# A change to a kernel

A Trainium2 kernel in Tile. Each change is traced through the code before it is run; then its result is given, and at the end why.

## The inputs

From the reference program:

~~~python
D_MODEL = 1024
BATCH = 1
SEQ = 256
DEPTH = 2
N_META = 16
BLOCK = 128
PAD = BLOCK - N_META
ROPE_THETA = 10000.0
NORM_EPS = 1e-6
MASK_VALUE = -1e30
MLA_HEADS = 8
MLA_Q_LORA = 256
MLA_KV_LORA = 128
MLA_NOPE = 64
MLA_ROPE = 32
MLA_V = 64
MLA_QK = MLA_NOPE + MLA_ROPE
SB_HEADS = 8
SB_HEAD_DIM = 64
DIFF_HEADS = 4
DIFF_HEAD_DIM = 64
DIFF_V_DIM = 2 * DIFF_HEAD_DIM
N_BRANCHES = 3
MLA_OUT = MLA_HEADS * MLA_V
SB_OUT = SB_HEADS * SB_HEAD_DIM
DIFF_QK = DIFF_HEADS * 2 * DIFF_HEAD_DIM
DIFF_OUT = DIFF_HEADS * DIFF_V_DIM
BRANCH_WIDTH = MLA_OUT + SB_OUT + DIFF_OUT
D_FF = 4 * D_MODEL
IN_SIZES = (MLA_Q_LORA, MLA_KV_LORA, MLA_ROPE,
            SB_OUT, SB_OUT, SB_OUT,
            DIFF_QK, DIFF_QK, DIFF_OUT,
            N_BRANCHES * D_MODEL)
IN_COLS = sum(IN_SIZES)
kernel_name = "hybrid_mla_stickbreak_diffattn_gated"
_drawn_inputs = setup_inputs
def setup_inputs(seed: int = 0) -> dict:
    key = jax.random.key(seed)
    ks = jax.random.split(key, 24)
    f32 = jnp.float32
    def nrm(k, shape, scale):
        return jax.random.normal(k, shape, f32) * scale
    def gain(k, shape):
        return 1.0 + 0.02 * jax.random.normal(k, shape, f32)
    return {
        "x": jax.random.normal(ks[0], (BATCH, SEQ, D_MODEL), f32),
        "meta_tokens": nrm(ks[1], (N_META, D_MODEL), 1.0),
        "ln1_g": gain(ks[2], (DEPTH, D_MODEL)),
        "w_in": nrm(ks[3], (DEPTH, D_MODEL, IN_COLS), D_MODEL ** -0.5),
        "mla_cq_norm_g": gain(ks[4], (DEPTH, MLA_Q_LORA)),
        "mla_ckv_norm_g": gain(ks[5], (DEPTH, MLA_KV_LORA)),
        "mla_w_uq": nrm(ks[6], (DEPTH, MLA_Q_LORA, MLA_HEADS * MLA_QK), MLA_Q_LORA ** -0.5),
        "mla_w_ukv": nrm(ks[7], (DEPTH, MLA_KV_LORA, MLA_HEADS * (MLA_NOPE + MLA_V)), MLA_KV_LORA ** -0.5),
        "mla_q_norm_g": gain(ks[8], (DEPTH, MLA_QK)),
        "mla_k_norm_g": gain(ks[9], (DEPTH, MLA_QK)),
        "diff_q_norm_g": gain(ks[10], (DEPTH, DIFF_HEAD_DIM)),
        "diff_k_norm_g": gain(ks[11], (DEPTH, DIFF_HEAD_DIM)),
        "diff_lambda": nrm(ks[12], (DEPTH, 4, DIFF_HEAD_DIM), 0.1),
        "diff_out_norm_g": gain(ks[13], (DEPTH, DIFF_V_DIM)),
        "gate_b": nrm(ks[14], (DEPTH, N_BRANCHES * D_MODEL), 0.02),
        "w_branch": nrm(ks[15], (DEPTH, BRANCH_WIDTH, D_MODEL), MLA_OUT ** -0.5),
        "w_out": nrm(ks[16], (DEPTH, D_MODEL, D_MODEL), D_MODEL ** -0.5),
        "ln2_g": gain(ks[17], (DEPTH, D_MODEL)),
        "w_ff1": nrm(ks[18], (DEPTH, D_MODEL, D_FF), D_MODEL ** -0.5),
        "w_ff2": nrm(ks[19], (DEPTH, D_FF, D_MODEL), D_FF ** -0.5),
    }
def setup_inputs(seed=0):
    import zlib
    import numpy as np
    out = dict(_drawn_inputs(seed))
    spreads = {}
    factors = {'ln1_g': 2.768,
     'mla_cq_norm_g': 8.0,
     'mla_ckv_norm_g': 8.0,
     'mla_q_norm_g': 8.0,
     'mla_k_norm_g': 8.0,
     'diff_q_norm_g': 5.381,
     'diff_k_norm_g': 6.024,
     'diff_lambda': 3.669,
     'diff_out_norm_g': 5.369,
     'gate_b': 8.0}
    for name, (base, spread) in spreads.items():
        noise = np.random.default_rng([zlib.crc32(name.encode()), seed]).standard_normal(out[name].shape)
        drawn = base * np.exp(spread * noise) if base else spread * noise
        out[name] = __import__('jax').numpy.asarray(drawn.astype(out[name].dtype))
    for name, factor in factors.items():
        out[name] = (out[name] * factor).astype(out[name].dtype)
    return out
~~~

## The kernel

This version passes the check below. Parts that the changes do not touch are left out, as marked.

~~~python
import math
from contextlib import ExitStack
import numpy as np
import concourse.bass as bass
import concourse.tile as tile
from concourse import mybir
from concourse._compat import with_exitstack
F32 = mybir.dt.float32
F32R = mybir.dt.float32r
BF16 = mybir.dt.bfloat16
AF = mybir.ActivationFunctionType
ALU = mybir.AluOpType
AX = mybir.AxisListType
P = 128
DM = 1024
SEQ = 256
NMETA = 16
T = SEQ + NMETA
DEPTH = 2
KD = DM // P
EPS = 1e-6
NEG = -1e30
LOG_EXP_SET = 6
MLA_H, NOPE, ROPE, QK = 8, 64, 32, 96
CH = ((0, 16), (16, 128), (144, 128))
NSLOT = 4 * T
def weight_plan():
    plan = [("cq", 0, 1024), ("cq", 1, 1024), ("ckv", 0, 1024), ("kr", 0, 256)]
    plan += [("sbq", 0, 1024), ("sbk", 0, 1024), ("sbv", 0, 1024)]
    plan += [("uq", 0, 768), ("uq", 1, 768), ("ukv", 0, 1024)]
    for j in range(1, 4):
        plan += [("sbq", j, 1024), ("sbk", j, 1024), ("sbv", j, 1024)]
    for j in range(4):
        plan += [("dq", j, 1024), ("dk", j, 1024), ("dv", j, 1024)]
    plan += [("gate", j, 1024) for j in range(24)]
    for j in range(KD):
        plan += [("wbab", j, 1024), ("wbc", j, 512)]
    plan += [("wo", j, 1024) for j in range(KD)]
    plan += [("ff1", j, 1024) for j in range(32)]
    for j in range(KD):
        plan += [("ff2", 4 * j + i, 1024) for i in range(4)]
    return plan
def dma_groups(first):
# ... lines 44 to 52 left out
    groups.append(cur)
# ... lines 54 to 60 left out
C_N = 864 + 384
@with_exitstack
def hybrid_trunk_kernel(ctx: ExitStack, tc: tile.TileContext, xin, wall, pcol, prow, consts, out):
    nc = tc.nc
# ... lines 65 to 81 stand in the diff
    def load_log_exp(after=()):
        ins = S.add_instruction(
            mybir.InstLoadActFuncSet(
                name=nc.get_next_instruction_name(), engine=S.engine, ins=[], outs=[],
# ... lines 86 to 92 left out
    def table_act(out, in_, func, **kw):
# ... lines 94 to 117 left out
    upper = cpool.tile([P, P], F32R, name="upper")
    V.tensor_copy(upper, ct[:, C_U : C_U + P])
    negones = cpool.tile([P, P], F32R, name="negones")
# ... lines 121 to 123 left out
    def split(dH, dL, src):
        S.copy(dH, src)
        V.tensor_tensor(out=dL, in0=src, in1=f(dH), op=ALU.subtract)
    def mm3(ps, a, b, start, stop):
        aH, aL = a
        bH, bL = b
        PE.matmul(ps, lhsT=aH, rhs=bH, start=start, stop=False)
        PE.matmul(ps, lhsT=aL, rhs=bH, start=False, stop=False)
        PE.matmul(ps, lhsT=aH, rhs=bL, start=False, stop=stop)
# ... lines 133 to 135 left out
        y = pl.tile(shape, F32, tag=f"rs{shape[-1]}" if pool else "row", name="rs_y")
        w = pl.tile(shape, F32, tag=f"rs{shape[-1]}" if pool else "row", name="rs_w")
        table_act(y, ss, AF.Ln, scale=1.0 / n, bias=eps[:np_])
        table_act(y, y, AF.Exp, scale=-0.5)
        S.activation(w, y, AF.Square, scale=math.sqrt(0.5 / n))
        V.scalar_tensor_tensor(out=w, in0=ss, scalar=n * EPS, in1=w, op0=ALU.add, op1=ALU.mult)
        V.scalar_tensor_tensor(out=dst, in0=w, scalar=1.5, in1=y, op0=ALU.subtract, op1=ALU.mult, reverse0=True)
    class Stream:
# ... lines 144 to 155 left out
            rt = raw_p.tile([P, 2048], F32, tag="raw", name="rawt")
# ... lines 157 to 162 left out
        def next(self, name, idx):
            if not self.units:
                self.pull()
            u, rt, o = self.units.pop(0)
            assert u[0] == name and u[1] == idx, (u, name, idx)
            n = u[2]
            h = wh_p.tile([P, 1024], F32R, tag="wh", name="wh")
            lo = wl_p.tile([P, 1024], F32R, tag="wl", name="wl")
            split(h[:, :n], lo[:, :n], rt[:, o : o + n])
            return h, lo
    ws = Stream()
    class NormIn:
# ... lines 175 to 191 left out
                sq = row_p.tile([P, T], F32, tag="row", name="sq")
# ... lines 193 to 195 left out
        def finish(self):
            o = self.off
            ps = ps_t.tile([P, 512], F32, tag="t", name="ps_ss")
            PE.matmul(ps[:, : T - o], lhsT=ones, rhs=self.ss[:, o:], start=True, stop=True)
            self.rstd = st_p.tile([P, T], F32, tag="rstd", name="rstd")
            rsqrt_from_sum(self.rstd[:, o:], ps[:, : T - o], DM, [P, T - o])
    def blocks(w, kc, m=P):
        return w[0][:, kc * m : kc * m + m], w[1][:, kc * m : kc * m + m]
    def proj(h, name, idx, c0, m=P):
        w = ws.next(name, idx)
        ps = ps_acc.tile([P, 512], F32, tag="acc", name="acc")
# ... lines 207 to 221 stand in the diff
        q0 = 0 if l == 0 else NMETA
        NQ = T - q0
        qch = CH[(0 if l == 0 else 1) :]
        last = l == DEPTH - 1
        rstd = h.rstd
# ... lines 227 to 229 left out
        pr = st_p.tile([P, 1, PR_N], F32, tag="pr", name="pr", bufs=1)
        nc.scalar.dma_start(pr, prow[:, l : l + 1, :])
        cgq = st_p.tile([P, 3, 2, 32], F32, tag="cgq", name="cgq", bufs=1)
        cgk = st_p.tile([P, 3, 2, 32], F32, tag="cgk", name="cgk", bufs=1)
        dgq = st_p.tile([P, 3, 2, 64], F32, tag="dgq", name="dgq", bufs=1)
        dgk = st_p.tile([P, 3, 2, 64], F32, tag="dgk", name="dgk", bufs=1)
        for dst, src, o, d in ((cgq, ropeM, PR_QG, 32), (cgk, ropeM, PR_KG, 32), (dgq, ropeD, PR_DQ, 64), (dgk, ropeD, PR_DK, 64)):
            for s in range(2):
                g = pr[:, 0, o + s * d : o + (s + 1) * d].unsqueeze(1).to_broadcast([P, 3, d])
                V.tensor_tensor(out=dst[:, :, s, :], in0=src[:, :, s, :], in1=g, op=ALU.mult)
# ... lines 240 to 242 left out
        V.tensor_tensor(out=ltv, in0=lv[:, :, 0, :], in1=lv[:, :, 1, :], op=ALU.mult)
# ... lines 244 to 246 left out
        V.tensor_tensor(out=le[:, 2:3], in0=le[:, 1:2], in1=le[:, 0:1], op=ALU.subtract)
        V.tensor_scalar(le[:, 3:4], le[:, 2:3], -lam_init, None, op0=ALU.add)
        neglam = le[:, 3:4]
# ... lines 250 to 262 stand in the diff
            sqs = []
            for t in tiles:
                sq = row_p.tile([P, T], F32, tag="row", name="sq")
                S.activation(sq[:, c0:], t[:, c0:], AF.Square)
                sqs.append(sq)
            ps = ps_t.tile([P, 512], F32, tag="t", name="ps_lat")
            for i, sq in enumerate(sqs):
                PE.matmul(ps[:, :m], lhsT=ones, rhs=sq[:, c0:], start=i == 0, stop=i == len(sqs) - 1)
            rs = row_p.tile([P, T], F32, tag="row", name="rs_lat")
            rsqrt_from_sum(rs[:, c0:], ps[:, :m], n, [P, m])
# ... lines 273 to 282 stand in the diff
        norm_latent([cq[:, 0, :], cq[:, 1, :]], q0, 2 * P, [col(PC_CQ), col(PC_CQ + 1)], lnH[:2], lnL[:2])
        def evac_row(ps, c0, name):
            t = row_p.tile([P, T], F32, tag="row", name=name)
            V.tensor_tensor(out=t[:, c0:], in0=ps[:, : T - c0], in1=rstd[:, c0:], op=ALU.mult)
            return t
        def make_v(vT, starts, dup=True):
            ps = ps_t.tile([P, 512], F32, tag="t", name="ps_vt")
# ... lines 290 to 297 stand in the diff
            dst = [t.rearrange("p c (a d) -> p c a d", a=3)[:, :, 0::2, :] for t in vv]
            split(dst[0], dst[1], src)
            return vv
        mla = {}
        def mla_prep():
            uq = [ws.next("uq", 0), ws.next("uq", 1)]
            ukv = ws.next("ukv", 0)
            mla["ukv"] = ukv
            ss = st_p.tile([P, 48], F32, tag="mss", name="mss")
            V.memset(ss, 1.0)
            ssq = ss[:, :24].rearrange("p (c h) -> p c h", c=3)
            ssk = ss[:, 24:].rearrange("p (c h) -> p c h", c=3)
            qr, kr = {}, {}
            ps = ps_t.tile([P, 512], F32, tag="t", name="ps_kr")
            pk = ps[:, :96].rearrange("p (c d) -> p c d", c=3)
            for c, s0 in enumerate((0, 16, 144)):
                PE.transpose(pk[:, c, :], krT[:32, s0 : s0 + P], ident[:32, :32])
            krt = st_p.tile([P, 3, 32], F32, tag="krt", name="krt")
            S.copy(krt, pk)
            ksq = st_p.tile([P, 3, 32], F32, tag="krw", name="ksq")
            S.activation(ksq, pk, AF.Square)
            skr = st_p.tile([P, 3], F32, tag="skr", name="skr")
            V.reduce_sum(skr, ksq, axis=AX.X)
            krr = st_p.tile([P, 3, 32], F32, tag="krr", name="krr")
            kw = st_p.tile([P, 3, 32], F32, tag="krw", name="kw")
            V.tensor_tensor(out=krr, in0=krt, in1=cgk[:, :, 0, :], op=ALU.mult)
# ... lines 324 to 335 stand in the diff
                V.reduce_sum(ssk[:n, c, :], sq[:n].rearrange("p (h d) -> p h d", h=8), axis=AX.X)
                V.tensor_scalar(ssk[:n, c, :], ssk[:n, c, :], skr[:n, c : c + 1], None, op0=ALU.add)
                kr[c] = kv
                yield
# ... lines 340 to 347 stand in the diff
                        mm3(
                            ps[:n, :384],
                            (lnH[k][:, s0 : s0 + n], lnL[k][:, s0 : s0 + n]),
                            (uq[k][0][:, hf * 384 : hf * 384 + 384], uq[k][1][:, hf * 384 : hf * 384 + 384]),
                            k == 0,
                            k == 1,
                        )
                    S.copy(qv[:n, hf * 4 : hf * 4 + 4, :], ps[:n, :384].rearrange("p (h d) -> p h d", h=4))
                    sq = pm_p.tile([P, 512], F32, tag="pm", name="sqq")
                    S.activation(sq[:n, :384], ps[:n, :384], AF.Square)
                    V.reduce_sum(ssq[:n, c, hf * 4 : hf * 4 + 4], sq[:n, :384].rearrange("p (h d) -> p h d", h=4), axis=AX.X)
                qr[c] = qv
                yield
            rs = st_p.tile([P, 48], F32, tag="mrs", name="mrs")
            rsqrt_from_sum(rs, ss, QK, [P, 48], pool=st_p)
            rsq = rs[:, :24].rearrange("p (c h) -> p c h", c=3)
            rsk = rs[:, 24:].rearrange("p (c h) -> p c h", c=3)
            for c, (s0, n) in enumerate(CH):
                kv = kr[c]
                V.tensor_tensor(
                    out=kv[:n, :, 32:], in0=kv[:n, :, 32:], in1=rsk[:n, c, :].unsqueeze(2).to_broadcast([n, 8, 64]), op=ALU.mult
                )
                V.tensor_tensor(
                    out=kv[:n, :, :32],
                    in0=krr[:n, c, :].unsqueeze(1).to_broadcast([n, 8, 32]),
                    in1=rsk[:n, c, :].unsqueeze(2).to_broadcast([n, 8, 32]),
                    op=ALU.mult,
# ... lines 375 to 377 left out
                qv = qr[c]
                V.tensor_tensor(out=qv[:n], in0=qv[:n], in1=rsq[:n, c, :].unsqueeze(2).to_broadcast([n, 8, 96]), op=ALU.mult)
                a = pm_p.tile([P, 512], F32, tag="pm", name="ra")
# ... lines 381 to 388 left out
        def softmax_scores(qa, ka, scale, name):
            ps = ps_s.tile([P, 512], F32, tag="s", name="ps_s")
            regs = [(0, 144, 128, 16 - q0, 272 - 144), (144, 272, 128, 144 - q0, 0)]
            if q0 == 0:
                regs.append((416, 16, 16, 0, 144))
            pm = pm_p.tile([P, 512], F32, tag="pm", name=name)
            st = st_p.tile([P, 16], F32, tag="smx", name="smx", bufs=6)
            if q0 == 0:
                V.memset(st, 1.0)
            for r, (o, nk, nq, qo, mo) in enumerate(regs):
                mm3(
                    ps[:nq, o : o + nk],
                    (qa[0][:, qo : qo + nq], qa[1][:, qo : qo + nq]),
                    (ka[0][:, :nk], ka[1][:, :nk]),
                    True,
                    True,
                )
                V.tensor_tensor_reduce(
                    out=pm[:nq, o : o + nk], in0=ps[:nq, o : o + nk], in1=maskq[:nq, mo : mo + nk], scale=1.0, scalar=-3e38,
                    op0=ALU.add, op1=ALU.max, accum_out=st[:nq, r : r + 1],
                )
            nr = len(regs)
            V.tensor_scalar(st[:, 4 : 4 + nr], st[:, :nr], -scale, None, op0=ALU.mult)
            for r, (o, nk, nq, qo, mo) in enumerate(regs):
                table_act(
                    pm[:nq, o : o + nk], pm[:nq, o : o + nk], AF.Exp, scale=scale, bias=st[:nq, 4 + r : 5 + r],
                    accum_out=st[:nq, 8 + r : 9 + r],
                )
            V.reciprocal(st[:, 12 : 12 + nr], st[:, 8 : 8 + nr])
            return pm, st[:, 12:], regs
        def probs_T(pm):
            p1 = ps_t.tile([P, 512], F32, tag="t", name="ps_p1")
            p0 = ps_t.tile([P, 512], F32, tag="t", name="ps_p0")
            if q0 == 0:
                PE.matmul(p0[:16, :16], lhsT=pm[:16, 416:432], rhs=ident[:16, :16], start=True, stop=True)
            o0 = 16 - q0
            PE.transpose(p1[:, 0:128], pm[:, 16:144], ident)
            PE.transpose(p1[:, 128:256], pm[:, 160:288], ident)
# ... lines 427 to 434 stand in the diff
        def pv_softmax(pv, vsl, pt, first, final):
            hh, ll = pt
            o1, o2 = 16 - q0, 144 - q0
            def prod(c, np_, src, o, n, st, sp):
                vh, vl = vsl(c)
                mm3(pv[:, o : o + n], (vh[:np_], vl[:np_]), (hh[:np_, src : src + n], ll[:np_, src : src + n]), st, sp)
# ... lines 441 to 458 stand in the diff
                        if s0 < c0:
                            continue
                        PE.transpose(ps[:96, s0 - c0 : s0 - c0 + n], src[c][:n, hd, :], ident[:n, :n])
                    gc = pc[:96, l, g : g + 1]
                    S.activation(ht[:96, 2 * i, : T - c0], ps[:96, : T - c0], AF.Copy, scale=gc)
                    V.scalar_tensor_tensor(
# ... lines 465 to 485 stand in the diff
            t = row_p.tile([P, T], F32, tag="row", name="sbq")
            V.scalar_tensor_tensor(out=t[:, q0:], in0=ps[:, :NQ], scalar=0.125, in1=rstd[:, q0:], op0=ALU.mult, op1=ALU.mult)
            split(ht[:, 0, q0:], ht[:, 1, q0:], t[:, q0:])
            yield
            ps = proj(h, "sbk", j, 0)
            t = evac_row(ps, 0, "sbk")
            split(ht[:, 2, :], ht[:, 3, :], t)
            yield
            ps = proj(h, "sbv", j, 0)
            t = evac_row(ps, 0, "sbv")
            sbv[j] = (ht, t)
            yield
        sbv = {}
        def sb_pair(j):
            ht, vT = sbv[j]
            vv = make_v(vT, (0, 128, 144))
# ... lines 502 to 508 stand in the diff
                k = (ht[rows, 2, :], ht[rows, 3, :])
                z = ps_s.tile([P, 512], F32, tag="s", name="ps_z")
                for (k0, o, c0, n) in regs:
                    mm3(z[:, o : o + n], (k[0][:, k0 : k0 + P], k[1][:, k0 : k0 + P]), (q[0][:, c0:], q[1][:, c0:]), o == 0, False)
# ... lines 513 to 547 stand in the diff
            tv = t[:, : 3 * T].rearrange("p (a t) -> p a t", a=3)
            for i, (nm, c0) in enumerate((("dq", q0), ("dk", 0), ("dv", 0))):
                ps = proj(h, nm, j, c0)
                V.tensor_tensor(out=tv[:, i, c0:], in0=ps[:, : T - c0], in1=rstd[:, c0:], op=ALU.mult)
                dfv[j] = tv
                yield
        def df_head(j):
# ... lines 555 to 559 left out
            for i in range(2):
                lo = 1 if (i == 0 and q0) else 0
                ps = ps_t.tile([P, 512], F32, tag="t", name="ps_dt")
# ... lines 563 to 569 stand in the diff
                S.activation(sqv[:, lo:], pv3[:, lo:], AF.Square)
                if lo:
                    V.memset(ss[:, 6 * i : 6 * i + 2], 1.0)
                V.reduce_sum(ss[:, 6 * i + 2 * lo : 6 * i + 6], sq[:, 128 * lo : 384].rearrange("p (c d) -> p c d", d=64), axis=AX.X)
                raw.append((rw, lo))
            yield
            rsqrt_from_sum(rs, ss, 64, [P, 12], pool=st_p)
            ht = v4(big("hd", F32R))
            for i, ((rw, lo), tab, c0) in enumerate(zip(raw, (dgq, dgk), (q0, 0))):
                n = 3 - lo
                r6 = rw[:, lo:].rearrange("p c (m d) -> p c m d", m=2)
                rsb = rs[:, 6 * i + 2 * lo : 6 * i + 6].rearrange("p (c m) -> p c m", m=2).unsqueeze(3).to_broadcast([P, n, 2, 64])
                V.tensor_tensor(out=r6, in0=r6, in1=rsb, op=ALU.mult)
                b = pm_p.tile([P, 512], F32, tag="pm", name="drb")
# ... lines 584 to 586 left out
                V.tensor_tensor(out=bv[:, :, :, :32], in0=r6[:, :, :, 32:], in1=tb(1, 0, 32), op=ALU.mult)
                V.tensor_tensor(out=bv[:, :, :, 32:], in0=r6[:, :, :, :32], in1=tb(1, 32, 64), op=ALU.mult)
                V.tensor_tensor(out=r6, in0=r6, in1=tb(0, 0, 64), op=ALU.mult)
                V.tensor_tensor(out=r6, in0=r6, in1=bv, op=ALU.add)
                ps = ps_t.tile([P, 512], F32, tag="t", name="ps_dT")
                for c in range(lo, 3):
                    s0, m = CH[c]
                    PE.transpose(ps[:, s0 - c0 : s0 - c0 + m], rw[:m, c, :], ident[:m, :m])
                split(ht[:, 2 * i, : T - c0], ht[:, 2 * i + 1, : T - c0], ps[:, : T - c0])
            ps = ps_t.tile([P, 512], F32, tag="t", name="ps_dv")
# ... lines 597 to 603 stand in the diff
            yield
            pms = []
            for m in range(2):
                rows = slice(64 * m, 64 * m + 64)
                pms.append(softmax_scores((ht[rows, 0, :], ht[rows, 1, :]), (ht[rows, 2, :], ht[rows, 3, :]), 0.125, "pmd"))
                yield
            (p1, r1, regs), (p2, r2, _) = pms
            nr = len(regs)
            V.tensor_scalar(r2[:, :nr], r2[:, :nr], neglam, None, op0=ALU.mult)
            for r, (o, nk, nq, qo, mo) in enumerate(regs):
                V.tensor_scalar(p2[:nq, o : o + nk], p2[:nq, o : o + nk], r2[:nq, r : r + 1], None, op0=ALU.mult)
                V.scalar_tensor_tensor(
                    out=p1[:nq, o : o + nk], in0=p1[:nq, o : o + nk], scalar=r1[:nq, r : r + 1], in1=p2[:nq, o : o + nk],
                    op0=ALU.mult, op1=ALU.add,
                )
# ... lines 619 to 625 stand in the diff
            yield
            ps = ps_t.tile([P, 512], F32, tag="t", name="ps_do")
            PE.matmul(ps[:, :NQ], lhsT=ones, rhs=sq[:, :NQ], start=True, stop=True)
            rso = row_p.tile([P, T], F32, tag="row", name="rso")
            rsqrt_from_sum(rso[:, :NQ], ps[:, :NQ], P, [P, NQ])
            on = row_p.tile([P, T], F32, tag="row", name="on")
            V.scalar_tensor_tensor(out=on[:, :NQ], in0=pv[:, :NQ], scalar=dog, in1=rso[:, :NQ], op0=ALU.mult, op1=ALU.mult)
            oH, oL = v4(outs["c"][0]), v4(outs["c"][1])
            split(oH[:, j, :NQ], oL[:, j, :NQ], on[:, :NQ])
            yield
        dogt = st_p.tile([P, 1], F32, tag="dog", name="dog")
        V.tensor_scalar(dogt, col(PC_DO), 1.0 - lam_init, None, op0=ALU.mult)
# ... lines 638 to 647 stand in the diff
                if next(g, "end") == "end":
                    return False
            return True
        def drain(g):
            while run(g):
                pass
# ... lines 654 to 692 stand in the diff
            sig.append(i)
        load_log_exp(sig)
        mg = [(v4(big("mgH", F32R)), v4(big("mgL", F32R))) for _ in range(2)]
        for j in range(KD):
            wab = ws.next("wbab", j)
            wc = ws.next("wbc", j)
            m = row_p.tile([P, T], F32, tag="row", name="mrg")
            for b, (br, w, o) in enumerate((("a", wab, 0), ("b", wab, 4), ("c", wc, 0))):
                ps = ps_acc.tile([P, 512], F32, tag="acc", name="acc")
                oH, oL = v4(outs[br][0]), v4(outs[br][1])
# ... lines 703 to 709 stand in the diff
                    t = row_p.tile([P, T], F32, tag="row", name="mrt")
                    V.tensor_tensor(out=t[:, :NQ], in0=ps[:, :NQ], in1=g, op=ALU.mult)
                    V.tensor_tensor(out=m[:, :NQ], in0=m[:, :NQ], in1=t[:, :NQ], op=ALU.add)
            split(mg[j // 4][0][:, j % 4, :NQ], mg[j // 4][1][:, j % 4, :NQ], m[:, :NQ])
        n2 = NormIn(l, PC_LN2, q0)
        def wo_rhs(k):
            return mg[k // 4][0][:, k % 4, :NQ], mg[k // 4][1][:, k % 4, :NQ]
# ... lines 717 to 750 stand in the diff
            ps = ps_acc.tile([P, 512], F32, tag="acc", name="acc")
            for i in range(4):
# ... lines 753 to 760 stand in the diff
            if last:
                nc.sync.dma_start(out[j], xT[:, j, q0:])
            else:
# ... lines 764 to 766 left out
    for kc in range(KD):
# ... lines 768 to 860 left out
def kernel(**inputs):
# ... lines 862 to 865 left out
    args = [
        nc.dram_tensor(n, a.shape, mybir.dt.from_np(a.dtype), kind="ExternalInput").ap() for n, a in arrays.items()
    ]
    args.append(nc.dram_tensor("out", (KD, P, SEQ), F32, kind="ExternalOutput").ap())
# ... lines 870 to 874 left out
~~~

## The check

Each version is built for the chip and then run in the instruction-level simulator with its race detector on. The run must end, and the outputs must be finite and agree with the reference within bounds. A version can fail by a data race, a semaphore race, a deadlock, NaN or inf, wrong values, a read of memory that it has not written, or a refusal by the build. The simulator fills memory that was never written with NaN and refuses most reads of bytes that still belong to an earlier tile. Tile gives a tile its slot at its first write; tiles of one tag take their slots in the order in which the code first writes them, while other ready work may be reordered; a deadlock over slots is found when the kernel is built. The race detector takes semaphore waits and drains, with what follows from them, as order. Queue order serves between TensorE's matmuls and transposes, except in the row-tile case below; on another engine it does not order a compute instruction's write after an earlier compute instruction's read, whatever the distance. It also counts as data races, when nothing orders them, two engines on one PSUM bank and 32-partition quadrant, reads included; two matmuls from different row tiles of one tiling mode into one bank and quadrant; and two Pool instructions in which different Q7 cores both read or both write the same 16 partitions, the cores being counted from each operand's start partition. A wait on an engine's compute instruction covers its earlier compute instructions. Most reads of SBUF or PSUM bytes last written under another tensor's name are refused, padding included.

## Change 1, to the kernel above

~~~diff
--- before.py
+++ after.py
@@ -65,17 +65,18 @@
     PS = bass.MemoryType.PSUM
     cpool = ctx.enter_context(tc.tile_pool(name="cpool", bufs=1))
     raw_p = ctx.enter_context(tc.tile_pool(name="raw", bufs=3))
-    wh_p = ctx.enter_context(tc.tile_pool(name="wh", bufs=4))
-    wl_p = ctx.enter_context(tc.tile_pool(name="wl", bufs=4))
+    wh_p = ctx.enter_context(tc.tile_pool(name="wh", bufs=3))
+    wl_p = ctx.enter_context(tc.tile_pool(name="wl", bufs=3))
     xg_p = ctx.enter_context(tc.tile_pool(name="xg", bufs=1))
-    big_p = ctx.enter_context(tc.tile_pool(name="big", bufs=17))
+    big_p = ctx.enter_context(tc.tile_pool(name="big", bufs=10))
+    huge_p = ctx.enter_context(tc.tile_pool(name="huge", bufs=3))
+    v_p = ctx.enter_context(tc.tile_pool(name="vp", bufs=2))
     row_p = ctx.enter_context(tc.tile_pool(name="row", bufs=6))
     st_p = ctx.enter_context(tc.tile_pool(name="st", bufs=2))
     pm_p = ctx.enter_context(tc.tile_pool(name="pm", bufs=5))
-    ps_acc = ctx.enter_context(tc.tile_pool(name="ps_acc", bufs=3, space=PS))
-    ps_s = ctx.enter_context(tc.tile_pool(name="ps_s", bufs=2, space=PS))
-    ps_t = ctx.enter_context(tc.tile_pool(name="ps_t", bufs=2, space=PS))
-    ps_v = ctx.enter_context(tc.tile_pool(name="ps_v", bufs=1, space=PS))
+    ps_acc = ctx.enter_context(tc.tile_pool(name="ps_acc", bufs=2, space=PS))
+    ps_s = ctx.enter_context(tc.tile_pool(name="ps_s", bufs=3, space=PS))
+    ps_t = ctx.enter_context(tc.tile_pool(name="ps_t", bufs=3, space=PS))
     V, S, PE, G = nc.vector, nc.scalar, nc.tensor, nc.gpsimd
     NOSYNC = mybir.DependencyInfo(mybir.DependencyClass.NoSync, mybir.DependencyReason.DATA)
     epoch = {"load": None, "users": []}
@@ -207,15 +208,22 @@
         for kc in range(KD):
             mm3(ps[:m, : T - c0], blocks(w, kc, m), (h.H[:, kc, c0:], h.L[:, kc, c0:]), kc == 0, kc == KD - 1)
         return ps
+    def group_banks(n):
+        return [
+            ps_acc.tile([P, 512], F32, tag="acc", name="acc") if i < 2 else ps_s.tile([P, 512], F32, tag="s", name="accs")
+            for i in range(n)
+        ]
     def proj_group(h, names, c0s):
         wl = [ws.next(n, i) for n, i in names]
-        pss = [ps_acc.tile([P, 512], F32, tag="acc", name="acc") for _ in names]
+        pss = group_banks(len(names))
         for kc in range(KD):
             for w, ps, c0 in zip(wl, pss, c0s):
                 mm3(ps[:, : T - c0], blocks(w, kc), (h.H[:, kc, c0:], h.L[:, kc, c0:]), kc == 0, kc == KD - 1)
         return pss
     def big(name, dt=F32):
         return big_p.tile([P, NSLOT], dt, tag="big", name=name)
+    def huge(name, dt=F32):
+        return huge_p.tile([P, 2304], dt, tag="huge", name=name)
     def v4(t, n=T):
         return t[:, : 4 * n].rearrange("p (a t) -> p a t", a=4)
     def layer(l, h):
@@ -250,13 +258,14 @@
         outs = {}
         for b in "abc":
             outs[b] = (big("o%sH" % b, F32R), big("o%sL" % b, F32R))
-        ps_cq0, ps_cq1, ps_ckv = proj_group(h, [("cq", 0), ("cq", 1), ("ckv", 0)], [q0, q0, 0])
+        ps_cq0, ps_cq1 = proj_group(h, [("cq", 0), ("cq", 1)], [q0, q0])
         lat = big("lat")
         cq = lat[:, : 2 * T].rearrange("p (a t) -> p a t", a=2)
         ckv = lat[:, 2 * T : 3 * T]
         krT = lat[:, 3 * T : 4 * T]
         for i, ps in ((0, ps_cq0), (1, ps_cq1)):
             V.tensor_tensor(out=cq[:, i, q0:], in0=ps[:, :NQ], in1=rstd[:, q0:], op=ALU.mult)
+        ps_ckv = proj(h, "ckv", 0, 0)
         V.tensor_tensor(out=ckv, in0=ps_ckv[:, :T], in1=rstd, op=ALU.mult)
         def norm_latent(tiles, c0, n, gcols, dH, dL):
             m = T - c0
@@ -273,10 +282,9 @@
             for t, g, i in zip(tiles, gcols, range(len(tiles))):
                 V.scalar_tensor_tensor(out=t[:, c0:], in0=t[:, c0:], scalar=g, in1=rs[:, c0:], op0=ALU.mult, op1=ALU.mult)
                 split(dH[i][:, c0:], dL[i][:, c0:], t[:, c0:])
-        latn_H = big("latnH", F32R)
-        latn_L = big("latnL", F32R)
-        lnH = [latn_H[:, i * T : (i + 1) * T] for i in range(3)]
-        lnL = [latn_L[:, i * T : (i + 1) * T] for i in range(3)]
+        latn = huge("latn", F32R)
+        lnH = [latn[:, i * T : (i + 1) * T] for i in range(3)]
+        lnL = [latn[:, i * T : (i + 1) * T] for i in range(3, 6)]
         ps_kr = proj(h, "kr", 0, 0, 32)
         V.tensor_tensor(out=krT[:32], in0=ps_kr[:32, :T], in1=rstd[:32], op=ALU.mult)
         norm_latent([ckv], 0, P, [col(PC_CKV)], lnH[2:], lnL[2:])
@@ -290,8 +298,8 @@
             pv = ps[:, :384].rearrange("p (c d) -> p c d", c=3)
             for c, s0 in enumerate(starts):
                 PE.transpose(pv[:, c, :], vT[:, s0 : s0 + P], ident)
-            vt = (big("vH", F32R), big("vL", F32R))
-            vv = [t[:, :576].rearrange("p (c d) -> p c d", c=3) for t in vt]
+            vt = v_p.tile([P, 1152], F32R, tag="v", name="vHL")
+            vv = [vt[:, i * 576 : (i + 1) * 576].rearrange("p (c d) -> p c d", c=3) for i in range(2)]
             src = pv.rearrange("p c (a d) -> p c a d", a=2)
             for t in vv:
                 V.memset(f(t[:, :, 64:128]), 0.0)
@@ -324,12 +332,13 @@
             V.tensor_tensor(out=kw[:, :, :16], in0=krt[:, :, 16:], in1=cgk[:, :, 1, :16], op=ALU.mult)
             V.tensor_tensor(out=kw[:, :, 16:], in0=krt[:, :, :16], in1=cgk[:, :, 1, 16:], op=ALU.mult)
             V.tensor_tensor(out=krr, in0=krr, in1=kw, op=ALU.add)
+            kall = huge("kall").rearrange("p (c h d) -> p c h d", c=3, h=8)
+            qall = huge("qall").rearrange("p (c h d) -> p c h d", c=3, h=8)
             for c, (s0, n) in enumerate(CH):
                 ps = ps_s.tile([P, 512], F32, tag="s", name="ps_uk")
                 mm3(ps[:n, :512], (lnH[2][:, s0 : s0 + n], lnL[2][:, s0 : s0 + n]), (ukv[0][:, :512], ukv[1][:, :512]), True, True)
                 pv = ps[:, :512].rearrange("p (h d) -> p h d", h=8)
-                kt = big("kr%d" % c)
-                kv = kt[:, :768].rearrange("p (h d) -> p h d", h=8)
+                kv = kall[:, c]
                 S.copy(kv[:n, :, 32:], pv[:n])
                 sq = pm_p.tile([P, 512], F32, tag="pm", name="sqk")
                 S.activation(sq[:n], ps[:n, :512], AF.Square)
@@ -340,8 +349,7 @@
             for c, (s0, n) in enumerate(CH):
                 if s0 < q0:
                     continue
-                qt = big("qr%d" % c)
-                qv = qt[:, :768].rearrange("p (h d) -> p h d", h=8)
+                qv = qall[:, c]
                 for hf in range(2):
                     ps = ps_s.tile([P, 512], F32, tag="s", name="ps_uq")
                     for k in range(2):
@@ -427,8 +435,8 @@
             PE.transpose(p1[:, 256:384], pm[:, 288:416], ident)
             PE.transpose(p0[:, o0 : o0 + 128], pm[:, 0:128], ident)
             PE.transpose(p0[:, o0 + 128 : o0 + 256], pm[:, 144:272], ident)
-            hh = pm_p.tile([P, 656], F32R, tag="pt", name="ptH", bufs=2)
-            ll = pm_p.tile([P, 656], F32R, tag="ptl", name="ptL", bufs=2)
+            hh = pm_p.tile([P, 656], F32R, tag="pt", name="ptH", bufs=3)
+            ll = pm_p.tile([P, 656], F32R, tag="ptl", name="ptL", bufs=3)
             split(hh[:, :384], ll[:, :384], p1[:, :384])
             split(hh[:16, 384 : 384 + NQ], ll[:16, 384 : 384 + NQ], p0[:16, :NQ])
             return hh, ll
@@ -441,18 +449,17 @@
             prod(0, 16, 384, 0, NQ, first, False)
             prod(1, P, 0, o1, 256, False, False)
             prod(2, P, 256, o2, 128, False, final)
-        def mla_heads():
+        def mla_pair(j):
             ukv = mla["ukv"]
-            pv = None
-            for hd in range(MLA_H):
-                if hd % 2 == 0:
-                    ps = ps_acc.tile([P, 512], F32, tag="acc", name="ps_vm")
-                    o = 512 + 64 * hd
-                    mm3(ps[:, :T], (ukv[0][:, o : o + P], ukv[1][:, o : o + P]), (lnH[2], lnL[2]), True, True)
-                    vT = row_p.tile([P, T], F32, tag="row", name="vTm")
-                    S.copy(vT, ps[:, :T])
-                    vv = make_v(vT, (0, 16, 144))
+            ps = ps_acc.tile([P, 512], F32, tag="acc", name="ps_vm")
+            o = 512 + P * j
+            mm3(ps[:, :T], (ukv[0][:, o : o + P], ukv[1][:, o : o + P]), (lnH[2], lnL[2]), True, True)
+            vT = row_p.tile([P, T], F32, tag="row", name="vTm")
+            S.copy(vT, ps[:, :T])
+            hts = []
+            for hd in (2 * j, 2 * j + 1):
                 ht = v4(big("hm", F32R))
+                hts.append(ht)
                 for i, (src, g, c0) in enumerate(((mla["q"], PC_QG, q0), (mla["k"], PC_KG, 0))):
                     ps = ps_t.tile([P, 512], F32, tag="t", name="ps_qkT")
                     for c, (s0, n) in enumerate(CH):
@@ -465,21 +472,23 @@
                         out=ht[:96, 2 * i + 1, : T - c0], in0=ps[:96, : T - c0], scalar=gc, in1=f(ht[:96, 2 * i, : T - c0]),
                         op0=ALU.mult, op1=ALU.subtract,
                     )
-                yield
-                pm, rc, regs = softmax_scores((ht[:96, 0, :], ht[:96, 1, :]), (ht[:96, 2, :], ht[:96, 3, :]), QK ** -0.5, "pmm")
+            yield
+            vv = make_v(vT, (0, 16, 144))
+            pms = []
+            for ht in hts:
+                pms.append(softmax_scores((ht[:96, 0, :], ht[:96, 1, :]), (ht[:96, 2, :], ht[:96, 3, :]), QK ** -0.5, "pmm"))
+            for pm, rc, regs in pms:
                 for r, (o, nk, nq, qo, mo) in enumerate(regs):
                     V.tensor_scalar(pm[:nq, o : o + nk], pm[:nq, o : o + nk], rc[:nq, r : r + 1], None, op0=ALU.mult)
-                yield
-                pt = probs_T(pm)
-                yield
-                par = hd % 2
-                if par == 0:
-                    pv = ps_v.tile([P, 512], F32, tag="v", name="pv_m")
-                pv_softmax(pv, lambda c: (vv[0][:, c, 64 * par : 64 * par + P], vv[1][:, c, 64 * par : 64 * par + P]), pt, par == 0, par == 1)
-                if par == 1:
-                    oH, oL = v4(outs["a"][0]), v4(outs["a"][1])
-                    split(oH[:, hd // 2, :NQ], oL[:, hd // 2, :NQ], pv[:, :NQ])
-                yield
+            yield
+            pts = [probs_T(pm) for pm, _, _ in pms]
+            yield
+            pv = ps_t.tile([P, 512], F32, tag="t", name="pv_m")
+            for par in range(2):
+                pv_softmax(pv, lambda c: (vv[0][:, c, 64 * par : 64 * par + P], vv[1][:, c, 64 * par : 64 * par + P]), pts[par], par == 0, par == 1)
+            oH, oL = v4(outs["a"][0]), v4(outs["a"][1])
+            split(oH[:, j, :NQ], oL[:, j, :NQ], pv[:, :NQ])
+            yield
         def sb_proj(j):
             ht = v4(big("hs", F32R))
             ps = proj(h, "sbq", j, q0)
@@ -502,7 +511,7 @@
             NA = T - q0
             regs = ((0, 0, q0, NA), (128, NA, 128, 144), (144, NA + 144, 256, 16))
             W = NA + 160
-            pv = ps_v.tile([P, 512], F32, tag="v", name="pv_s")
+            zs, As = [], []
             for par in range(2):
                 rows = slice(64 * par, 64 * par + 64)
                 q = (ht[rows, 0, :], ht[rows, 1, :])
@@ -513,35 +522,46 @@
                 PE.matmul(z[:, 0 : 128 - q0], lhsT=identb, rhs=maskb[:, q0:128], start=False, stop=False)
                 PE.matmul(z[:, NA : NA + 128], lhsT=identb, rhs=maskb[:, 0:128], start=False, stop=False)
                 PE.matmul(z[:, NA + 144 : NA + 160], lhsT=identb, rhs=maskb[:, 128:144], start=False, stop=True)
+                zs.append(z)
+            for z in zs:
                 e = pm_p.tile([P, 512], F32, tag="pm", name="sbe")
                 S.activation(e[:, :W], z[:, :W], AF.Abs)
                 table_act(e[:, :W], e[:, :W], AF.Exp, scale=-1.0)
                 table_act(e[:, :W], e[:, :W], AF.Ln, bias=1.0)
                 V.scalar_tensor_tensor(out=e[:, :W], in0=z[:, :W], scalar=0.0, in1=e[:, :W], op0=ALU.max, op1=ALU.add)
-                sH = pm_p.tile([P, 656], F32R, tag="pt", name="spH", bufs=2)
-                sL = pm_p.tile([P, 656], F32R, tag="ptl", name="spL", bufs=2)
+                sH = pm_p.tile([P, 656], F32R, tag="pt", name="spH", bufs=3)
+                sL = pm_p.tile([P, 656], F32R, tag="ptl", name="spL", bufs=3)
                 split(sH[:, :W], sL[:, :W], e[:, :W])
-                yield
+                As.append((sH, sL))
+            yield
+            for z, (sH, sL) in zip(zs, As):
                 for s in (sH, sL):
                     lastp = s is sL
-                    PE.matmul(z[:, 0:NA], lhsT=upper, rhs=s[:, 0:NA], start=False, stop=False, skip_group_check=True)
-                    PE.matmul(z[:, 128 - q0 : NA], lhsT=negones, rhs=s[:, NA : NA + 144], start=False, stop=False, skip_group_check=True)
-                    PE.matmul(z[:, 256 - q0 : NA], lhsT=negones, rhs=s[:, NA + 144 : NA + 160], start=False, stop=False, skip_group_check=True)
-                    PE.matmul(z[:, NA : NA + 144], lhsT=upper, rhs=s[:, NA : NA + 144], start=False, stop=False, skip_group_check=True)
-                    PE.matmul(z[:, NA + 128 : NA + 144], lhsT=negones, rhs=s[:, NA + 144 : NA + 160], start=False, stop=False, skip_group_check=True)
-                    PE.matmul(z[:, NA + 144 : NA + 160], lhsT=upper, rhs=s[:, NA + 144 : NA + 160], start=False, stop=lastp, skip_group_check=True)
+                    kw = dict(start=False, skip_group_check=True)
+                    PE.matmul(z[:, 0:NA], lhsT=upper, rhs=s[:, 0:NA], stop=False, **kw)
+                    PE.matmul(z[:, 128 - q0 : NA], lhsT=negones, rhs=s[:, NA : NA + 144], stop=False, **kw)
+                    PE.matmul(z[:, 256 - q0 : NA], lhsT=negones, rhs=s[:, NA + 144 : NA + 160], stop=False, **kw)
+                    PE.matmul(z[:, NA : NA + 144], lhsT=upper, rhs=s[:, NA : NA + 144], stop=False, **kw)
+                    PE.matmul(z[:, NA + 128 : NA + 144], lhsT=negones, rhs=s[:, NA + 144 : NA + 160], stop=False, **kw)
+                    PE.matmul(z[:, NA + 144 : NA + 160], lhsT=upper, rhs=s[:, NA + 144 : NA + 160], stop=lastp, **kw)
+            As = []
+            for z in zs:
                 a = pm_p.tile([P, 512], F32, tag="pm", name="sba")
                 table_act(a[:, :W], z[:, :W], AF.Exp)
-                aH = pm_p.tile([P, 656], F32R, tag="pt", name="saH", bufs=2)
-                aL = pm_p.tile([P, 656], F32R, tag="ptl", name="saL", bufs=2)
+                aH = pm_p.tile([P, 656], F32R, tag="pt", name="saH", bufs=3)
+                aL = pm_p.tile([P, 656], F32R, tag="ptl", name="saL", bufs=3)
                 split(aH[:, :W], aL[:, :W], a[:, :W])
-                yield
+                As.append((aH, aL))
+            yield
+            pv = ps_t.tile([P, 512], F32, tag="t", name="pv_s")
+            for par in range(2):
+                aH, aL = As[par]
                 for c, (k0, o, c0, n) in enumerate(regs):
                     vs = tuple(t[:, c, 64 * par : 64 * par + P] for t in vv)
                     mm3(pv[:, c0 - q0 : NA], vs, (aH[:, o : o + n], aL[:, o : o + n]), par == 0 and c == 0, par == 1 and c == 2)
-                yield
             oH, oL = v4(outs["b"][0]), v4(outs["b"][1])
             split(oH[:, j, :NQ], oL[:, j, :NQ], pv[:, :NQ])
+            yield
         dfv = {}
         def df_proj(j):
             t = big("dqkv")
@@ -563,7 +583,7 @@
                 pv3 = ps[:, :384].rearrange("p (c d) -> p c d", c=3)
                 for c in range(lo, 3):
                     PE.transpose(pv3[:, c, :], tv[:, i, starts[c] : starts[c] + P], ident)
-                rw = big("draw")[:, :384].rearrange("p (c d) -> p c d", c=3)
+                rw = pm_p.tile([P, 512], F32, tag="pm", name="draw")[:, :384].rearrange("p (c d) -> p c d", c=3)
                 S.copy(rw[:, lo:], pv3[:, lo:])
                 sq = pm_p.tile([P, 512], F32, tag="pm", name="dsq")
                 sqv = sq[:, :384].rearrange("p (c d) -> p c d", c=3)
@@ -597,7 +617,7 @@
             pv3 = ps[:, :384].rearrange("p (c d) -> p c d", c=3)
             for c in range(3):
                 PE.transpose(pv3[:, c, :], tv[:, 2, starts[c] : starts[c] + P], ident)
-            vt = big("dv", F32R)
+            vt = v_p.tile([P, 1152], F32R, tag="v", name="dv")
             vH = vt[:, :384].rearrange("p (c d) -> p c d", c=3)
             vL = vt[:, 384:768].rearrange("p (c d) -> p c d", c=3)
             split(vH, vL, pv3)
@@ -619,7 +639,7 @@
             yield
             pt = probs_T(p1)
             yield
-            pv = ps_v.tile([P, 512], F32, tag="v", name="pv_d")
+            pv = ps_t.tile([P, 512], F32, tag="t", name="pv_d")
             pv_softmax(pv, lambda c: (vH[:, c, :], vL[:, c, :]), pt, True, True)
             sq = row_p.tile([P, T], F32, tag="row", name="sqo")
             S.activation(sq[:, :NQ], pv[:, :NQ], AF.Square)
@@ -638,10 +658,10 @@
         dog = dogt[:, 0:1]
         gates = []
         def gate_proj(j):
-            if j % 4 == 0:
-                gates.append(v4(big("gate")))
+            if j % 8 == 0:
+                gates.append(huge("gate")[:, : 8 * T].rearrange("p (a t) -> p a t", a=8))
             ps = proj(h, "gate", j, q0)
-            V.tensor_tensor(out=gates[j // 4][:, j % 4, :NQ], in0=ps[:, :NQ], in1=rstd[:, q0:], op=ALU.mult)
+            V.tensor_tensor(out=gates[j // 8][:, j % 8, :NQ], in0=ps[:, :NQ], in1=rstd[:, q0:], op=ALU.mult)
             yield
         def run(g, n=1):
             for _ in range(n):
@@ -654,39 +674,37 @@
         def chain(*gs):
             for g in gs:
                 yield from g()
-        fill = []
-        drain(sb_proj(0))
-        prep = mla_prep()
-        drain(prep)
-        att = chain(
-            mla_heads,
-            *[lambda j=j: sb_pair(j) for j in range(4)],
-            *[lambda j=j: df_head(j) for j in range(4)],
-        )
-        n_att = 8 * 4 + 4 * 6 + 4 * 7
-        fills = []
-        for j in range(1, 4):
-            fills.append((3, sb_proj(j)))
-        for j in range(4):
-            fills.append((3, df_proj(j)))
-        for j in range(24):
-            fills.append((1, gate_proj(j)))
-        n_fill = sum(n for n, _ in fills)
+        lanes = [
+            [(3, mla_prep)] + [(3, lambda j=j: mla_pair(j)) for j in range(4)] + [(15 + 3 * j, lambda j=j: df_head(j)) for j in (0, 2)],
+            [(3 + 3 * j, lambda j=j: sb_pair(j)) for j in range(4)] + [(15 + 3 * j, lambda j=j: df_head(j)) for j in (1, 3)],
+        ]
+        active = [None, None]
         done = 0
-        used = 0
+        def advance():
+            busy = False
+            for i, lane in enumerate(lanes):
+                if active[i] is None and lane and done >= lane[0][0]:
+                    active[i] = lane.pop(0)[1]()
+                if active[i] is not None and not run(active[i]):
+                    active[i] = None
+                    if lane and done >= lane[0][0]:
+                        active[i] = lane.pop(0)[1]()
+                        run(active[i])
+                busy = busy or active[i] is not None or bool(lane)
+            return busy
+        fills = [(3, sb_proj(j)) for j in range(4)] + [(3, df_proj(j)) for j in range(4)] + [(1, gate_proj(j)) for j in range(24)]
         for n, g in fills:
             for _ in range(n):
                 run(g)
                 done += 1
-                want = min(n_att, (done * n_att) // (n_fill - 2))
-                while used < want:
-                    run(att)
-                    used += 1
-        drain(att)
+                advance()
+            drain(g)
+        while advance():
+            pass
         users = list(epoch["users"])
         sig = []
         for j in range(24):
-            g = gates[j // 4][:, j % 4, :NQ]
+            g = gates[j // 8][:, j % 8, :NQ]
             i = S.activation(g, g, AF.Sigmoid, bias=col(PC_GB + j)).ins
             for u in users if j == 0 else sig[:1]:
                 tc.add_manual_dep(i, u.name, NOSYNC, reason="table order")
@@ -703,7 +721,7 @@
                 for k in range(4):
                     mm3(ps[:, :NQ], blocks(w, o + k), (oH[:, k, :NQ], oL[:, k, :NQ]), k == 0, k == 3)
                 gi = 8 * b + j
-                g = gates[gi // 4][:, gi % 4, :NQ]
+                g = gates[gi // 8][:, gi % 8, :NQ]
                 if b == 0:
                     V.tensor_tensor(out=m[:, :NQ], in0=ps[:, :NQ], in1=g, op=ALU.mult)
                 else:
@@ -717,34 +735,42 @@
         def wo_done(j, ps):
             V.tensor_tensor(out=xT[:, j, q0:], in0=xT[:, j, q0:], in1=ps[:, :NQ], op=ALU.add)
             n2.feed(j)
-        wl = [ws.next("wo", j) for j in range(3)]
-        pss = [ps_acc.tile([P, 512], F32, tag="acc", name="acc") for _ in range(3)]
+        wl = [ws.next("wo", j) for j in range(2)]
+        pss = group_banks(2)
         for k in range(KD):
             for w, ps in zip(wl, pss):
                 mm3(ps[:, :NQ], blocks(w, k), wo_rhs(k), k == 0, k == KD - 1)
-        for j in range(3):
+        for j in range(2):
             wo_done(j, pss[j])
-        for j in range(3, KD):
+        for j in range(2, KD):
             w = ws.next("wo", j)
             ps = ps_acc.tile([P, 512], F32, tag="acc", name="acc")
             for k in range(KD):
                 mm3(ps[:, :NQ], blocks(w, k), wo_rhs(k), k == 0, k == KD - 1)
             wo_done(j, ps)
-        acts = [(v4(big("fH", F32R)), v4(big("fL", F32R))) for _ in range(8)]
+        acts = {}
+        def act_pair(i):
+            g, r = divmod(i, 4)
+            if g not in acts:
+                if g < 3:
+                    t = huge("fHL", F32R)
+                    acts[g] = (v4(t), v4(t[:, 4 * T :]))
+                else:
+                    acts[g] = (v4(big("fH", F32R)), v4(big("fL", F32R)))
+            return acts[g][0][:, r, :NQ], acts[g][1][:, r, :NQ]
         def ff1_done(i, ps):
             r = row_p.tile([P, T], F32, tag="row", name="ffr")
             S.activation(r[:, :NQ], ps[:, :NQ], AF.Relu)
             s = row_p.tile([P, T], F32, tag="row", name="ffs")
             V.tensor_tensor(out=s[:, :NQ], in0=r[:, :NQ], in1=r[:, :NQ], op=ALU.mult)
-            aH, aL = acts[i // 4]
-            split(aH[:, i % 4, :NQ], aL[:, i % 4, :NQ], s[:, :NQ])
-        pss = proj_group(n2, [("ff1", i) for i in range(3)], [q0] * 3)
-        for i in range(3):
+            split(*act_pair(i), s[:, :NQ])
+        pss = proj_group(n2, [("ff1", i) for i in range(2)], [q0] * 2)
+        for i in range(2):
             ff1_done(i, pss[i])
         n2.finish()
         r2 = st_p.tile([P, T], F32, tag="r2", name="r2", bufs=1)
         S.activation(r2[:, q0:], n2.rstd[:, q0:], AF.Square)
-        for i in range(3, 32):
+        for i in range(2, 32):
             ff1_done(i, proj(n2, "ff1", i, q0))
         nxt = None if last else NormIn(l + 1, PC_LN1, 0)
         for j in range(KD):
@@ -753,8 +779,7 @@
                 w = ws.next("ff2", 4 * j + i)
                 for k in range(8):
                     kk = 8 * i + k
-                    aH, aL = acts[kk // 4]
-                    mm3(ps[:, :NQ], blocks(w, k), (aH[:, kk % 4, :NQ], aL[:, kk % 4, :NQ]), kk == 0, kk == 31)
+                    mm3(ps[:, :NQ], blocks(w, k), act_pair(kk), kk == 0, kk == 31)
             t = row_p.tile([P, T], F32, tag="row", name="fft")
             V.tensor_tensor(out=t[:, :NQ], in0=ps[:, :NQ], in1=r2[:, q0:], op=ALU.mult)
             V.tensor_tensor(out=xT[:, j, q0:], in0=xT[:, j, q0:], in1=t[:, :NQ], op=ALU.add)
~~~

### Trace

1. Hunks in order.
- Pools: `wh`/`wl` 4→3, `big` 17→10, new `huge` (3 × [P,2304]), new `vp` (2 × [P,1152]); PSUM `acc` 2, `s` 3, `t` 3, `ps_v` removed.
- `group_banks`, `huge` helpers; `proj_group` is now called with 2 names.
- `ckv` projected alone; `latn` becomes one `huge` tile.
- `make_v` and `dv` move to tag "v"; `kall`, `qall` to "huge"; `draw` to "pm"; "pt"/"ptl" 2→3.
- `mla_heads` becomes `mla_pair`; `sb_pair` is restaged; all `pv` tiles move to tag "t".
- Gates: three "huge" tiles of 8 rows.
- Schedule: two lanes, one `advance()` per fill step.
- `wo`/`ff1` groups of 2; `act_pair` uses "huge" for g<3 and "big" otherwise.

2. Shapes and space. PSUM is 2+3+3 = 8 banks. `latn` needs 6·272 = 1632 ≤ 2304, `kall` 3·8·96 = 2304, gates and `fHL` 8·272 = 2176, `vHL` 2·576 = 1152. SBUF change per partition: `big` −7·4352 = −30464, `wh`/`wl` −8192, `huge` +27648, `vp` +9216, "pt"/"ptl" +5248. The net is +3456 bytes. The total cannot be formed, because `xg`, `cpool` and `NormIn` allocations are left out.

3. Schedule by hand, layer 0. Fill steps 1–3 are `sb_proj(0)`. At done=3 both lanes start. Lane 0 runs `mla_prep` to its first `yield`, which includes:
`uq = [ws.next("uq", 0), ws.next("uq", 1)]` and `ukv = ws.next("ukv", 0)`.
The plan has uq0, uq1, ukv after sbv0, so the stream assertion holds. `drain(g)` then only ends `sb_proj(0)`. At done=4 the fill is `sb_proj(1)`, whose `proj` calls `ws.next("sbq", 1)`.

4. Do three "wh" slots carry this? The three units uq0, uq1, ukv take three "wh" and three "wl" tiles. sbq1 is the fourth and needs one of them released. The readers:
- uq0 and uq1 are last read in the q loop of `mla_prep`, steps done=6,7,8.
- ukv is last read in `mla_pair(3)`, `mm3(ps[:, :T], (ukv[0][:, o : o + P] ...`.
So the `split` of sbq1 waits for the last `uq` matmul at c=2, which the code writes four steps later. That alone is not a cycle, since ready work may be reordered. The question is whether the `uq` matmuls depend on anything ordered behind sbq1.

5. What the `uq` matmuls need. They write `ps_uq`, tag "s", 3 slots. First writes of tag "s" in code order:
- done=3: `ps_uk` c0 (s1), then `sb_pair(0)` `ps_z` par0 (s2), par1 (s3).
- done=4: `ps_uk` c1 (s4) takes s1's slot after its copy and Square. `sb_pair(0)` stage 2 runs the `upper`/`negones` matmuls and the Exp, the last readers of s2 and s3.
- done=5: `ps_uk` c2 (s5). `sb_pair(0)` stage 3, `pv_s`.
- done=6: fill is sbv1. Lane 0 runs q c0: `ps_uq` hf0, hf1 (s6, s7). Lane 1: `run` returns False on `sb_pair(0)`, then `done >= 6` starts `sb_pair(1)` at once: `make_v`, then `ps_z` par0, par1 (s8, s9).
- done=7: q c1, `ps_uq` (s10, s11).
- done=8: q c2, `ps_uq` (s12, s13).

6. Closing the chain. s8 is first written by `mm3(z[:, o : o + n], (k[0][:, k0 : k0 + P], ...), (q[0][:, c0:], q[1][:, c0:]), ...)`, which reads `ht` of `sb_proj(1)`. `ht[:, 0]` and `ht[:, 1]` come from `proj(h, "sbq", 1, q0)`, whose matmuls read the "wh" tile of sbq1. Tiles of one tag are first written in code order, so s10 to s13 come after s8. The cycle:
- sbq1's "wh" tile needs a release of uq0, uq1 or ukv.
- uq0 and uq1 are released after the matmuls into s10–s13.
- s10 is first written after s8.
- s8 needs sbq1.
The ukv exit is closed as well. `ukv` is read by `mla_pair(0..3)` into `ps_vm`, tag "acc". In code order those tiles follow the `acc` tile of `proj` for sbq1, whose first write needs the sbq1 weights. With 4 slots the passing code kept one slot rotating, and it drained `mla_prep` before sbq1. Both protections are removed. No schedule breaks this cycle, and a slot deadlock is found at build.

7. Is the earlier part free of a stop? `proj_group` holds cq0 and cq1 in 2 of 3 "wh" slots and both "acc" banks. The `cq` multiplies release the banks before `ps_ckv`. ckv, kr, sbq0, sbk0 and sbv0 each release after their own matmuls, which depend only on `h`. uq0, uq1 and ukv then get their slots. The stream runs freely up to sbq1.

8. Tag "huge". `latn`, `kall` and `qall` fill the three slots. `mla_prep` ends at done=9, and `mla_pair(j)` starts at 10, 14, 18, 22. `latn` is last read at done=22 by `ps_vm`, and `kall`/`qall` by the transposes of the same step. The first gate tile is written at done=25, after all three last reads in code order. This tag closes. In the feed-forward part the `fHL` tiles follow the last gate reads in the merge loop.

9. Tag "big", 10 slots, feed-forward part. g=3..7 takes 5·2 = 10 tiles. The `mg` tiles are last read by the `wo` matmuls, which precede them, so it fits exactly provided `NormIn` holds no "big" tile; those lines are left out. In the attention part, up to six `outs` tiles, `lat`, and the `hs`, `hm`, `dqkv` and `hd` tiles compete for 10 slots. This can add further waits, all later than step 6.

10. Tag "v", 2 slots. `sb_pair(0)` takes one at done=3, released by `pv_s` at done=5. `sb_pair(1)` takes one at 6, `sb_pair(2)` at 9, `mla_pair(0)` at 11. Each lane holds one at a time, which two slots carry.

11. PSUM accumulation in `pv_s`. `start` is set only for `par == 0 and c == 0`, which writes columns 0:NA. Later matmuls add inside that range. The tile is written and evacuated within one stage. The two `z` tiles are separate banks, so the two 64-row tiles never share one.

12. Weighing. The cycle of step 6 involves only printed lines and the code-order rule for first writes, and it holds on every schedule in layer 0. The SBUF growth of 3456 bytes leaves some chance of a space refusal, which cannot be summed. The forecast is a deadlock over slots, reported when the kernel is built.

Verdict before the run: it deadlocks (chance of passing: 4 in 100).

### Result

The version deadlocked.

~~~text
DeadlockException: Deadlock detected!
Tile smx_2067 (needed by I-2068, InstMemset from kernel.py::405) is waiting for a slot of tag 'smx' (without tag= or offset=, a tile's tag is its name) of pool 'st' (bufs=6); all of that tag's slots are held by smx_1383, smx_1404, smx_1703, smx_1724, smx_1984, smx_2046.
Tile cgq_6611 (needed by I-6615, InstTensorTensor from kernel.py::247) is waiting for a slot of tag 'cgq' (without tag= or offset=, a tile's tag is its name) of pool 'st' (bufs=1); all of that tag's slots are held by cgq_170.
Tile dgq_6613 (needed by I-6619, InstTensorTensor from kernel.py::247) is waiting for a slot of tag 'dgq' (without tag= or offset=, a tile's tag is its name) of pool 'st' (bufs=1); all of that tag's slots are held by dgq_172.
Tile dgk_6614 (needed by I-6621, InstTensorTensor from kernel.py::247) is waiting for a slot of tag 'dgk' (without tag= or offset=, a tile's tag is its name) of pool 'st' (bufs=1); all of that tag's slots are held by dgk_173.
Tile wh_560 (needed by I-562, InstTensorCopy from kernel.py::126) is waiting for a slot of tag 'wh' (without tag= or offset=, a tile's tag is its name) of pool 'wh' (bufs=3); all of that tag's slots are held by wh_463, wh_467, wh_473.
Tile rawt_979 (needed by I-980, InstDMACopy from kernel.py::158) is waiting for a slot of tag 'raw' of pool 'raw' (bufs=3); all of that tag's slots are held by rawt_471, rawt_638, rawt_810.
Tile vHL_1290 (needed by I-1291, InstMemset from kernel.py::305) is waiting for a slot of tag 'v' of pool 'vp' (bufs=2); all of that tag's slots are held by vHL_1032, vHL_760.
If the tiles on a line above must be live at the same time, raise bufs= for their tag or give some of them another tag.
  line 895, in kernel: with tile.TileContext(nc) as tc:
~~~

## Trying a fix

Steps 4 to 6 found it: wh_560, the unit sbq1, waits while wh_463, wh_467 and wh_473 hold uq0, uq1 and ukv. mla_prep must finish before sbq1 is taken; that costs no SBUF, unlike a fourth "wh" and "wl" slot.

~~~diff
--- before.py
+++ after.py
@@ -676,9 +676,9 @@
                 yield from g()
         lanes = [
-            [(3, mla_prep)] + [(3, lambda j=j: mla_pair(j)) for j in range(4)] + [(15 + 3 * j, lambda j=j: df_head(j)) for j in (0, 2)],
+            [(3, lambda j=j: mla_pair(j)) for j in range(4)] + [(15 + 3 * j, lambda j=j: df_head(j)) for j in (0, 2)],
             [(3 + 3 * j, lambda j=j: sb_pair(j)) for j in range(4)] + [(15 + 3 * j, lambda j=j: df_head(j)) for j in (1, 3)],
         ]
         active = [None, None]
-        done = 0
+        done = 3
         def advance():
             busy = False
@@ -693,5 +693,7 @@
                 busy = busy or active[i] is not None or bool(lane)
             return busy
-        fills = [(3, sb_proj(j)) for j in range(4)] + [(3, df_proj(j)) for j in range(4)] + [(1, gate_proj(j)) for j in range(24)]
+        drain(sb_proj(0))
+        drain(mla_prep())
+        fills = [(3, sb_proj(j)) for j in range(1, 4)] + [(3, df_proj(j)) for j in range(4)] + [(1, gate_proj(j)) for j in range(24)]
         for n, g in fills:
             for _ in range(n):
~~~

Both uq tiles are released before sbq1, so ukv holds one "wh" slot and two rotate. The "s" tiles peak at three, "big" at ten. "pt" reaches four against three slots in code order, but the awaited matmuls can run earlier, so no cycle shows. SBUF does not grow beyond the change's 3456 bytes, whose fit is unproven; that and the left-out df_head tiles are the main risks, and a pass is likelier than not. Chance of passing: 73 in 100.

The patched version passed the check.

The pass confirms that the deadlock is gone and every pool size of the change fits; the patched version was not run on a chip. The patch cures the fault, giving up the interleaving of `mla_prep` with the steps of `sb_pair` and `sb_proj` in code order. "mla_prep must finish before sbq1" is too strong: with `ukv` held, putting the uq0 and uq1 readers before sbq1 would open this cycle. A fourth "wh" and "wl" slot would open it too, for 8192 bytes more per partition, whose fit no run shows.

## Why change 1 failed

Two rules from the check decide the case: a tile takes its slot at its first write, and tiles of one tag are first written in code order. Reordering of ready work therefore cannot open a cycle that runs through two tags.

The original kernel was protected by `bufs=4` and by `drain(prep)` before sbq1. Only ukv stayed held, leaving three slots rotating. The change places sbq1 before the last `uq` readers and lets uq0, uq1 and ukv fill all three slots, and the slot order of tag "s" closes the cycle.

On a chip. The build stops while the instructions are being ordered, so no program exists and nothing reaches a chip.

The trace in hindsight. The forecast was right, and steps 4 to 6 decided it. Steps 8 and 10 place `mla_pair` too early. In the message `vHL_1290` lies 93 numbers before `smx_1383`, the first softmax tile listed, while `make_v` stands directly before the softmax in `mla_pair(0)`. So `vHL_1290` belongs to `sb_pair(3)` at done=12, and `mla_pair(0)` takes its "v" tile only after it, not at 11. The left-out end of `mla_prep` likely yields once per chunk, which gives starts at 12, 16, 20 and 24; the last reads of tag "huge" still precede the first gate tile at done=25. The one rotating slot of step 6 counts only while uq0, uq1 and ukv are all held; once the `uq` readers have run, only ukv is held and three rotate. The cycle depends on neither.

Steps 2 and 9 rested on left-out allocations (`xg`, `cpool`, `NormIn`). The patched version keeps every pool size of the change and passes, which settles the space doubt and the doubt about 10 "big" slots. The message's wait on tag 'v' likely stands behind the "wh" cycle and leaves the conclusion of step 10 intact, since the patched version keeps two slots. The trace named no second fault, and the run showed none.

To carry over. When a change lowers `bufs` of a streamed-weight tag or interleaves generators, count the tiles of that tag held across each `yield`. If they fill the slots, test whether their last readers wait for the next weight, either through data or because they write tiles of another tag that come, in code order, after a tile depending on that weight.
